# A change to a kernel

A Trainium2 kernel in raw Bass. Each change is traced through the code before it is run; then its result is given, and at the end why.

## The inputs

From the reference program:

~~~python
D_MODEL = 1024
BATCH = 1
SEQ = 256
DEPTH = 2
N_MEM = 256
HEAD_DIM = 64
N_MEM_HEADS = 4
MEM_WIDTH = N_MEM_HEADS * HEAD_DIM
CONV_WIDTH = D_MODEL - MEM_WIDTH
CONV_K = 3
N_Q_HEADS = CONV_WIDTH // HEAD_DIM
N_KV_HEADS = 4
GROUP = N_Q_HEADS // N_KV_HEADS
Q_WIDTH = N_Q_HEADS * HEAD_DIM
KV_WIDTH = N_KV_HEADS * HEAD_DIM
A_PROJ = 3 * CONV_WIDTH + MEM_WIDTH
B_PROJ = Q_WIDTH + MEM_WIDTH
WINDOW = 128
BLOCK = 128
REL_BUCKETS = 32
REL_MAX_DIST = 128
D_FF = ((8 * D_MODEL + 3 * 256 - 1) // (3 * 256)) * 256
N_A = DEPTH // 2
N_B = DEPTH - N_A
EPS = 1e-5
N_MIXERS = 2
N_ML_LAYERS = (DEPTH + 1) // 2
N_NSA_LAYERS = DEPTH // 2
RMS_EPS = 1e-6
LN_EPS = 1e-6
NEG_INF = -1e30
ML_INNER = 2 * D_MODEL
ML_HEADS = 4
ML_DH = ML_INNER // ML_HEADS
ML_CONV = 4
ML_QKV_BLK = 4
ML_NBLK = ML_INNER // ML_QKV_BLK
ML_CHUNK = 64
NSA_HEADS = 16
NSA_GROUPS = 4
NSA_HPG = NSA_HEADS // NSA_GROUPS
NSA_DK = 64
NSA_DV = 64
NSA_INNER = NSA_HEADS * NSA_DV
ROPE_DIM = NSA_DK // 4
def setup_inputs(seed=0):
    out = dict(first_inputs(seed))
    for name, value in second_inputs(seed + 1).items():
        if name != "x":
            out[name + "_2"] = value
    return out
def setup_inputs(seed=0):
    import zlib
    import numpy as np
    out = dict(_drawn_inputs(seed))
    spreads = {}
    factors = {'kv_norm': 3.934,
     'b_sinks': 6.75,
     'mem_norm': 7.967,
     'ml_conv_b_2': 3.077,
     'ml_ln_w_2': 5.395,
     'ml_skip_2': 8.0,
     'nsa_norm_2': 8.0,
     'nsa_b_gate_2': 8.0,
     'nsa_cmp_pe_2': 4.659,
     'final_norm_2': 2.957}
    for name, (base, spread) in spreads.items():
        noise = np.random.default_rng([zlib.crc32(name.encode()), seed]).standard_normal(out[name].shape)
        drawn = base * np.exp(spread * noise) if base else spread * noise
        out[name] = __import__('jax').numpy.asarray(drawn.astype(out[name].dtype))
    for name, factor in factors.items():
        out[name] = (out[name] * factor).astype(out[name].dtype)
    return out
~~~

## The kernel

This version passes the check below. Parts that the changes do not touch are left out, as marked.

~~~python
from contextlib import ExitStack
import numpy as np
import concourse.bass as bass
from concourse import mybir
F32 = mybir.dt.float32
F32R = mybir.dt.float32r
ALU = mybir.AluOpType
ACT = mybir.ActivationFunctionType
AX_X = mybir.AxisListType.X
P = 128
T = 256
D = 1024
KC = D // P
HD = 64
CONV_CH = 6
DFF = 2816
FC = DFF // P
# ... lines 18 to 21 left out
ML_HEADS = 4
ML_CH = 16
# ... lines 24 to 70 left out
FFN_ORDER = [("gu", 0, j) for j in range(4)] + [e for g in range(FG) for e in (
    [("gu", g + 1, j) for j in range(4)] if g + 1 < FG else []) + [("out", 2 * g), ("out", 2 * g + 1)]]
OUT_ORDER = [("out", k) for k in range(KC)]
# ... lines 74 to 82 left out
PB_OUT = _plan(OUT_ORDER, [])
PF1 = _plan(FFN_ORDER, [])
Z_EARLY = (ML_CH - 2, ML_CH - 1)
# ... lines 86 to 92 left out
PM = _plan([("x", c) for c in range(3)] + [("z", c) for c in Z_EARLY] + [("x", c) for c in range(3, ML_CH)]
# ... lines 94 to 108 left out
Y_B = Y_FFN0 + FG
Y_FFN1 = Y_B + 8
# ... lines 111 to 113 left out
S_FFN0, S_FFN1, S_ML = 0, FC, 2 * FC
# ... lines 115 to 118 left out
(Q_A, Q_FFN0, Q_KV, Q_FFN1, Q_FINAL1, Q_ML, Q_NSA, Q_FINAL2) = range(8)
ROW_A, ROW_KV, ROW_ML, ROW_NSA = range(4)
def swa_head(i):
    c, par = i // 2, i % 2
    return 3 * (2 * (c // 3) + par) + c % 3
# ... lines 124 to 130 stand in the diff
            return ctx.enter_context(nc.semaphore(name))
        base = (nc.sbuf_base + 63) // 64 * 64
        room = nc.sbuf_usable_end - base
# ... lines 134 to 139 left out
        def place(name, at, shape, dt=F32):
            return nc.alloc_sbuf_tensor_at(name, shape, dt, offset=base + at)
        def own(name, shape, dt=F32):
            n = int(np.prod(shape[1:])) * 4
            return place(name, region(n), shape, dt)
# ... lines 145 to 148 left out
        hxa_at = region(16384)
        hxa = place("hxa", hxa_at, [P, KC, 2, T], F32R)
        xsq_at = region(8192)
# ... lines 152 to 159 stand in the diff
        cols = own("cols", [P, NCOLS])
        ident = own("ident", [P, P])
        ones = own("ones", [P, P])
        causal = own("causal", [P, P])
        rope = own("rope", [P, 2, T])
        perm = own("perm", [P, P])
        sel4 = own("sel4", [4, 4, P])
        w2 = own("w2", [P, 2, HD])
# ... lines 168 to 176 left out
        nmax = own("nmax", [P, 2, 6])
        sums = own("sums", [P, 3, 6])
        coef = own("coef", [P, 3, 6])
# ... lines 180 to 186 stand in the diff
        B = region(16384)
        C = region(17792)
        Dr = region(16384)
        E = region(16384)
        F = region(12 * 384 * 4)
# ... lines 192 to 196 left out
        gatew = place("gatew", E + 13824, [P, KC, 48])
# ... lines 198 to 209 left out
        x0T = place("x0T", F, [P, KC, T])
        prob = place("prob", C, [P, 3, 800])
        pT = place("pT", C + 9600, [P, 2, 1024])
# ... lines 213 to 226 stand in the diff
        g_n = place("g_n", A + 2048, [4, T])
        g_e = place("g_e", A + 3072, [4, T])
        g_F = place("g_F", A + 4096, [4, T])
# ... lines 230 to 236 left out
        h_t = place("h_t", A + 8192 + 7168, [P, T])
        h_sq = place("h_sq", F, [P, 4, T])
        h_w = place("h_w", F + 4096, [P, 2, 512])
# ... lines 240 to 246 stand in the diff
        blk = place("blk", F, [P, 2, 16, 4, NCMP])
        zs = place("zs", F + 8192, [P, 8, T])
        nq = place("nq", Dr, [P, 8, T])
# ... lines 250 to 269 left out
        ps = ctx.enter_context(nc.psum_tensor("ps", [P, 8, 512], F32))
        def col(name, i=0, n=1, rows=slice(0, P)):
            if name == "final1*ml":
                return gain2[:, i:i + 1]
            a = COLS[name][0] + i
            return cols[rows, a:a + n]
# ... lines 276 to 284 stand in the diff
            sem(n) for n in ("consts_set", "gain2_ready", "gw_ready", "bias_ready"))
        x_ready, sq_ready, sq_added, sq_summed, sumsq_ready, std_ready, rms_ready, rrow_turned = (
            sem(n) for n in ("x_ready", "sq_ready", "sq_added", "sq_summed", "sumsq_ready", "std_ready",
                             "rms_ready", "rrow_turned"))
        x_turned, ssq_ready, std2_ready, rt2_ready, diag_ready, rrow_made, rrow_ready, x1_ready, out_ready = (
            sem(n) for n in ("x_turned", "ssq_ready", "std2_ready", "rt2_ready", "diag_ready", "rrow_made",
                             "rrow_ready", "x1_ready", "out_ready"))
        xg_ready, ms_ready = sem("xg_ready"), sem("ms_ready")
        hi_ready, lo_ready = sem("hi_ready"), sem("lo_ready")
        swamask_landed = sem("swamask_landed")
        silu_ready, prod_ready, yhi_ready, y_ready, acc_done = (
            sem(n) for n in ("silu_ready", "prod_ready", "yhi_ready", "y_ready", "acc_done"))
        gu_done, h_ready, h_turned = (sem(n) for n in ("gu_done", "h_ready", "h_turned"))
        scores_ready, rowmax_ready, exp_ready, coef_ready, probs_ready, probs2_ready = (
# ... lines 299 to 309 stand in the diff
        ml_scored, ml_rows_made, ml_rows_copied, ml_log_decayed, ml_decayed, ml_masked, ml_weighed, v_centred = (
            sem(n) for n in ("ml_scored", "ml_rows_made", "ml_rows_copied", "ml_log_decayed", "ml_decayed",
                             "ml_masked", "ml_weighed", "v_centred"))
        ml_summed, ml_den_ready, ml_squared, ml_sq_summed, ml_var_ready, ml_std_ready, ml_normed, ml_done = (
            sem(n) for n in ("ml_summed", "ml_den_ready", "ml_squared", "ml_sq_summed", "ml_var_ready",
                             "ml_std_ready", "ml_normed", "ml_done"))
        q_turned, rt_ready, q_cos, q_roped = (sem(n) for n in ("q_turned", "rt_ready", "q_cos", "q_roped"))
        n_scored, n_max, n_cmax, n_exp, n_cexp, n_coef, n_sel, n_win, n_cmp, n_turned, n_copied, n_out, n_zeroed = (
            sem(n) for n in ("n_scored", "n_max", "n_cmax", "n_exp", "n_cexp", "n_coef", "n_sel", "n_win", "n_cmp",
                             "n_turned", "n_copied", "n_out", "n_zeroed"))
        glog_done, glog_copied, glog_turned, glog_ready, gexp_ready = (
            sem(n) for n in ("glog_done", "glog_copied", "glog_turned", "glog_ready", "gexp_ready"))
        blk_ready, h1_sum, h1_ready, cmp_sum, cmp_ready = (
            sem(n) for n in ("blk_ready", "h1_sum", "h1_ready", "cmp_sum", "cmp_ready"))
        z_tanh, z_silu = (sem(n) for n in ("z_tanh", "z_silu"))
        dve_chain, act_chain, out_stored = sem("dve_chain"), sem("act_chain"), sem("out_stored")
        def z_of(c):
            if c < 2:
                return zpre[:, c, :]
            return zlo[:, c, :] if c < 8 else zhi[:, c - 8, :]
# ... lines 330 to 337 left out
        class Chain:
            def __init__(self, eng, s):
                self.eng, self.sem, self.n = eng, s, 0
            def __call__(self, ins):
                ins.then_inc(self.sem, 1)
                self.n += 1
                self.eng.wait_ge(self.sem, self.n)
        block = ctx.enter_context(nc.Block())
        @block.sync
        def _(sp):
            sp.dma_start(raw[:, 0, :], stream[0]).then_inc(landed[0], 16)
            sp.dma_start(cols[:], cols_d).then_inc(cols_landed, 16)
            for u in range(1, RAW):
                sp.dma_start(raw[:, u % RAW, :], stream[u]).then_inc(landed[u % RAW], 16)
            def load(u, s):
                sp.wait_ge(wl_ready, u - RAW + 1)
                sp.dma_start(raw[:, s % RAW, :], stream[u]).then_inc(landed[s % RAW], 16)
            load(RAW, RAW)
            sp.dma_start(ident[:], ident_d).then_inc(ident_landed, 16)
            sp.dma_start(x[:], x_d).then_inc(x_landed, 16)
            load(RAW + 1, RAW + 1)
            sp.dma_start(mem[:], memT).then_inc(mem_landed, 16)
# ... lines 360 to 371 left out
        def _(pe):
# ... lines 373 to 378 left out
            def project_to(u, s, bank, free, hx, first=None):
                if free is not None:
                    pe.wait_ge(proj_taken, free)
# ... lines 382 to 390 left out
            def project_tokens(c, hx):
                if c.free:
                    pe.wait_ge(proj_taken, c.free)
# ... lines 394 to 532 left out
            def ffn(plan, f, rnd, y0, hs):
# ... lines 534 to 561 left out
                def group(g, i=None):
# ... lines 563 to 570 left out
                    pe.wait_ge(y_ready, at(y0 + g + 1, 2))
# ... lines 572 to 586 left out
            for j, e in enumerate(A_PRE):
# ... lines 588 to 597 left out
                if e[0] == "V":
                    pe.wait_ge(ident_landed, 16)
# ... lines 600 to 602 left out
            pe.wait_ge(consts_landed, 16 * 6)
# ... lines 604 to 609 left out
            project(PB["q", 0], hxa, 32)
            project(PB["q", 1], hxa)
# ... lines 612 to 641 stand in the diff
                elif c < ML_CH + 2:
                    project(PM["z", c - ML_CH], hxa)
                if c == 2:
# ... lines 645 to 667 stand in the diff
                if h >= 1:
# ... lines 669 to 674 stand in the diff
            pe.matmul(ps[0:36, 3, 0:T], gsel[:], gq[:], start=True, stop=True).then_inc(gsum_ready, 1)
            ml_scores(1)
            project(PM["z", 2], hxa)
            pe.wait_ge(g_ready, 1)
            for st in range(2):
# ... lines 680 to 686 stand in the diff
                pe.wait_ge(ml_weighed, h + 1)
                pe.wait_ge(v_centred, h + 1)
# ... lines 689 to 717 left out
            for h in range(ML_HEADS):
# ... lines 719 to 725 left out
                if h == ML_HEADS - 1:
                    pe.wait_ge(proj_taken, PM["z", Z_LATE - 1].n + 1)
# ... lines 728 to 730 left out
            def rope_turn(r, bank, at):
                e = (("ks", 0), ("ks", 1), ("kw", 0), ("kw", 1))[r] if r < 4 else ("q", r - 4)
                pe.wait_ge(proj_taken, PN[e].n + 1)
                if 2 <= r < 6:
                    pe.wait_ge(q_roped, r - 1)
                src = (ks[:, 0, :], ks[:, 1, :], kw[:, 0, :], kw[:, 1, :])[r] if r < 4 else nq[:, r - 4, :]
                pe.matmul(ps[:, bank, at:at + T], perm[:], src, start=True, stop=True).then_inc(q_turned, 1)
# ... lines 738 to 762 left out
            for j, e in enumerate(N_PRE):
# ... lines 764 to 769 left out
                if j == 2:
                    pe.wait_ge(w1_landed, 16)
# ... lines 772 to 889 left out
        def _(act):
            link = Chain(act, act_chain)
# ... lines 892 to 924 left out
            def highs(hx, gain, turned, banks, lows=None):
                for b in range(4):
# ... lines 927 to 929 left out
                    for k in (2 * b, 2 * b + 1):
                        act.activation(hx[:, k, 0, :], ps[:, banks[b], k % 2 * T:k % 2 * T + T], ACT.Copy,
                                       scale=col(gain, k)).then_inc(hi_ready, 1)
# ... lines 933 to 951 left out
            def exps(t):
# ... lines 953 to 958 left out
                def one(dst, src, j):
                    return act.activation(prob[:, t % 3, dst], src, ACT.Exp, bias=nmax[:, b, j:j + 1],
                                          accum_out=sums[:, t % 3, j:j + 1])
# ... lines 962 to 985 left out
            def ffn(plan, f, q, s0, y0, rnd, gain):
                u0 = plan["gu", 0, 0]
                def ahead_at(u, i):
                    v = u + AHEAD
                    if i is None:
                        split(v)
                        return
                    act.wait_ge(unit_done, 12 * i + (v - RING + 1))
                    act.wait_ge(landed[v % RAW], 64 * i + 16 * (v // RAW + 1))
                    act.activation(wh[:, v % RING, :], raw[:, v % RAW, :], ACT.Copy).then_inc(wh_ready, 1)
                def group(g, i=None):
                    def at(n, per):
                        return n if i is None else per * i + n
                    bank = 4 + 2 * (g % 2)
                    a = u0 + 3 + 6 * g
                    for t in range(2):
                        if t == 0:
                            act.wait_ge(gu_done, at(FG * f + g + 1, 2))
                        else:
                            act.wait_ge(unit_done, at((u0 + 6 * g + 2) if g else u0 + 4, 12))
                        act.activation(f_s[:, t, :], ps[:, bank + t, 0:T], ACT.Silu, scale=rt2[:, q, t:t + 1])\
                            .then_inc(silu_ready, 1)
                    ahead_at(a, i)
                    if g + 1 < FG:
                        ahead_at(a + 1, i)
                        ahead_at(a + 2, i)
                    act.wait_ge(h_turned, at(FG * f + g + 1, 2))
                    act.activation(y[:, 2 * (g % 2):2 * (g % 2) + 2, 0, :],
                                   ps[:, bank, :].rearrange("p (c t) -> p c t", c=2), ACT.Copy).then_inc(yhi_ready, 1)
                    for n in range(3, 6) if g + 1 < FG else ():
                        ahead_at(a + n, i)
                square_sum(q, 0, rnd)
                highs(hxa, gain, rnd, TURNED)
                ahead(u0)
                square_sum(q, 1, rnd)
                root2(q, 0)
                ahead(u0 + 1)
                ahead(u0 + 2)
                act.wait_ge(rt2_ready, q + 1)
                group(0)
                with act.Fori(0, (FG - 3) // 2) as i:
                    group(1, i)
                    group(2, i)
                group(FG - 2)
                group(FG - 1)
                ahead(u0 + 6 * FG - 2)
            for p in range(4):
                act.dma_start(x0T[:, 2 * p:2 * p + 2, :], xT[:, 2 * p:2 * p + 2, :]).then_inc(xT_landed[p], 16)
            split(0)
            act.wait_ge(cols_landed, 16)
# ... lines 1036 to 1045 left out
            for j, e in enumerate(A_PRE):
                if j == 1:
                    act.wait_ge(mem_landed, 16)
# ... lines 1049 to 1077 left out
            for c in range(ML_CH + 3):
                if c < ML_CH:
# ... lines 1080 to 1094 left out
                    elif c >= 3:
                        ahead(PM["x", c].u)
                elif c < ML_CH + 2:
                    ahead(PM["z", c - ML_CH].u)
# ... lines 1099 to 1111 stand in the diff
                    act.activation(xconv[:, c, :], cacc[:], ACT.Silu, bias=col("mlconvb", c)).then_inc(xconv_ready, 1)
# ... lines 1113 to 1120 stand in the diff
            act.wait_ge(g_m, 1)
            act.activation(g_em[:], g_n[:], ACT.Exp, scale=-1.0).then_inc(g_em_ready, 1)
            ahead(PM["z", 2].u)
            ahead(PM["z", 3].u)
            def decays(h):
                act.wait_ge(ml_log_decayed, h + 1)
                act.activation(h_em[:, h % 2, :], ps[:, 2, T:2 * T], ACT.Copy).then_inc(ml_rows_copied, 1)
# ... lines 1128 to 1131 left out
            def gate_silu(c):
                act.wait_ge(proj_taken, PM["z", Z_LATE - 1].n + 1)
                if c >= 2:
                    act.wait_ge(prod_ready, M_ML + c - 1)
                act.activation(z_s[:, c % 2, :], z_of(c), ACT.Silu).then_inc(silu_ready, 1)
# ... lines 1137 to 1165 left out
            for j, e in enumerate(N_PRE):
                ahead_of(PN[e], e)
                if j == 9:
# ... lines 1169 to 1171 left out
                    act.activation(glog[:], ps[0:48, 4, T:2 * T], ACT.Copy).then_inc(glog_copied, 1)
                if j == 11:
# ... lines 1174 to 1176 left out
                    act.activation(gates[:], gates[:], ACT.Exp, scale=-1.0).then_inc(gexp_ready, 1)
            def n_exps(t):
# ... lines 1179 to 1181 left out
                for st in range(2):
                    o = slice(st * P, st * P + P + st * P)
                    for b in range(2):
                        e = act.activation(nprob[:, t % 3, 384 * b + o.start:384 * b + o.stop],
                                           ps[:, 2 * (t % 2) + b, o], ACT.Exp,
                                           bias=nmax[:, t % 2, 2 * b + st:2 * b + st + 1],
                                           accum_out=sums[:, t % 3, 2 * b + st:2 * b + st + 1])
# ... lines 1189 to 1242 left out
        def _(dve):
            link = Chain(dve, dve_chain)
# ... lines 1245 to 1280 left out
            def take_from(u, bank, dst, r, scale=None):
                dve.wait_ge(unit_done, u + 1)
                src = ps[:, bank, 0:T]
# ... lines 1284 to 1294 left out
            def take_tokens(c, dst, r):
# ... lines 1296 to 1299 left out
                mm.then_inc(proj_taken, 1)
# ... lines 1301 to 1303 left out
            def residual(rnd, u_last):
                for p in range(4):
                    o = slice(p % 2 * 512, p % 2 * 512 + 512)
                    if p < 3:
                        dve.wait_ge(acc_done, 3 * rnd + p + 1)
                    else:
                        dve.wait_ge(unit_done, u_last + 1)
                    dve.tensor_tensor(x[:, p // 2, o], x[:, p // 2, o], ps[:, p, :], ALU.add).then_inc(x_ready, 1)
# ... lines 1312 to 1381 left out
                    mm.then_inc(probs_ready, 1)
            def head_low(t):
# ... lines 1384 to 1390 stand in the diff
                    low(v, v + 1 if i is None else 12 * i + (v + 1))
                def group(g, i=None):
                    def at(n, per):
                        return n if i is None else per * i + n
                    bank = 4 + 2 * (g % 2)
                    a = u0 + 3 + 6 * g
                    for t in range(2):
                        dve.wait_ge(silu_ready, at(s0 + 2 * g + t + 1, 4))
                        dve.scalar_tensor_tensor(out=f_h[:, t, :], in0=ps[:, bank + t, T:2 * T],
                                                 scalar=rt2[:, q, t:t + 1], in1=f_s[:, t, :], op0=ALU.mult,
                                                 op1=ALU.mult).then_inc(h_ready, 1)
                    ahead_at(a, i)
                    if g + 1 < FG:
                        ahead_at(a + 1, i)
                        ahead_at(a + 2, i)
                    dve.wait_ge(yhi_ready, at(y0 + g + 1, 2))
                    sl = slice(2 * (g % 2), 2 * (g % 2) + 2)
                    dve.tensor_tensor(y[:, sl, 1, :], ps[:, bank, :].rearrange("p (c t) -> p c t", c=2),
                                      y[:, sl, 0, :].bitcast(F32), ALU.subtract).then_inc(y_ready, 1)
                    for n in range(3, 6) if g + 1 < FG else ():
                        ahead_at(a + n, i)
                residual(rnd, u_last)
                lows_turned(hxa, gain, stage, TURNED)
                ahead(u_last)
                ahead(u0)
                invert2(q)
# ... lines 1417 to 1427 stand in the diff
            dve.memset(ones[:], 1.0).then_inc(consts_set, 1)
            dve.memset(eps[:, 0:1], EPS1)
# ... lines 1430 to 1432 left out
            dve.wait_ge(cols_landed, 16)
            low(0, 1)
            lows(x0T, hxa, "mix0", 0)
            dve.tensor_tensor(gain2[:], col("final1", 0, KC), col("ml", 0, KC), ALU.mult).then_inc(gain2_ready, 1)
            for u in range(1, 4):
                low(u, u + 1)
            def take_a(e):
# ... lines 1440 to 1451 left out
                dve.wait_ge(proj_taken, c.n + 1)
# ... lines 1453 to 1460 left out
            for j, e in enumerate(A_PRE):
# ... lines 1462 to 1464 left out
                if j == 0:
                    dve.wait_ge(ident_landed, 16)
# ... lines 1467 to 1479 left out
            def gate_weights():
                dve.wait_ge(consts_landed, 16 * 6)
                link(dve.tensor_copy(gwh[:], gatew[:]))
                dve.tensor_tensor(gwl[:], gatew[:], gwh[:].bitcast(F32), ALU.subtract).then_inc(gw_ready, 1)
# ... lines 1484 to 1499 left out
            for c in range(2):
                ahead(PB["q", c].u)
                take(PB["q", c], qm[:, c, :], R, scale=SCALE)
# ... lines 1503 to 1509 stand in the diff
            ahead(PF1["out", FC - 1])
            def norm_x(r, rows, done):
                for p in range(4):
                    xh = x[:, p // 2, p % 2 * 512:p % 2 * 512 + 512]
                    dve.scalar_tensor_tensor(out=xh, in0=xh, scalar=r[:, p // 2:p // 2 + 1],
# ... lines 1515 to 1531 stand in the diff
                        dve.scalar_tensor_tensor(out=ms[:], in0=rt2[:, Q_FINAL1, :], scalar=1.0 / D,
                                                 in1=rt2[:, Q_FINAL1, :], op0=ALU.mult, op1=ALU.mult)\
# ... lines 1534 to 1541 left out
                        for k in range(3):
                            take_from(PM["x", k].u, PM["x", k].bank, xpad[:, k, 3:T + 3], Rm)
                        for z in Z_EARLY:
# ... lines 1545 to 1551 stand in the diff
                        dve.wait_ge(xconv_ready, c)
                    link(dve.tensor_scalar(cacc[:], xp[:, 0:T], col("mlconv", c), None, ALU.mult))
                    for tap in (1, 2, 3):
                        e = dve.scalar_tensor_tensor(out=cacc[:], in0=xp[:, tap:tap + T],
                                                     scalar=col("mlconv", ML_CH * tap + c), in1=cacc[:],
                                                     op0=ALU.mult, op1=ALU.add)
                        if tap < 3:
                            link(e)
# ... lines 1560 to 1573 stand in the diff
                    take(PM["z", c - ML_CH - 1], z_of(c - ML_CH - 1), Rm)
            dve.wait_ge(gsum_ready, 1)
            dve.tensor_scalar(g_i[:], ps[0:4, 3, 0:T], col("bif", rows=slice(0, 4)), None, ALU.add)
# ... lines 1577 to 1584 stand in the diff
            link(dve.tensor_tensor(g_n[:], g_n[:], g_e[:], ALU.subtract))
            link(dve.tensor_tensor_scan(g_F[:], g_f[:], g_n[:], 0.0, ALU.mult, ALU.add))
# ... lines 1587 to 1609 left out
            def gated(a, b):
                for c in range(a, b):
                    if c < ML_CH:
                        dve.wait_ge(silu_ready, S_ML + c + 1)
                        if c >= 2:
# ... lines 1615 to 1621 stand in the diff
                        low_part(z_y[:, (c - 1) % 2, :], (c - 1) % 4, Y_ML + c - 1)
                        if c < ML_CH:
# ... lines 1624 to 1627 left out
            for h in range(ML_HEADS):
# ... lines 1629 to 1663 left out
                e.then_inc(ml_normed, 1)
                if h == ML_HEADS - 1:
# ... lines 1666 to 1672 stand in the diff
            residual(4, PM_OUT["out", ML_CH - 1])
            lows_turned(hxa, "nsa", 7, TURNED)
            ahead(PM_OUT["out", ML_CH - 1])
            def rotate(r, bank, at):
                src = (ks[:, 0, :], ks[:, 1, :], kw[:, 0, :], kw[:, 1, :])[r] if r < 4 else nq[:, r - 4, :]
# ... lines 1678 to 1681 left out
                dve.tensor_tensor(dst, dst, rt[:], ALU.add).then_inc(q_roped, 1)
# ... lines 1683 to 1726 left out
            def n_rope(c):
                dve.wait_ge(q_turned, 5 + c)
                dve.wait_ge(q_roped, 4 + c)
                dve.tensor_tensor(rt[:], ps[:, 7, T:2 * T], rope[:, 1, :], ALU.mult).then_inc(rt_ready, 1)
            def n_maxima(t):
# ... lines 1732 to 1734 left out
                dve.tensor_tensor(diag, diag, causal[:].unsqueeze(1).unsqueeze(1).to_broadcast([P, 2, 2, P]), ALU.add)                    .then_inc(dve_chain, 1)
# ... lines 1736 to 1742 left out
                dve.tensor_reduce(nm[:, :, 1], both[:, :, P:384], AX_X, ALU.max, negate=True).then_inc(n_max, 1)
# ... lines 1744 to 1831 left out
        def _(pool):
# ... lines 1833 to 1842 left out
            for dst, src in ((causal[:], causal_d), (rope[:], rope_d), (perm[:], perm_d), (sel4[:], sel_d),
                             (w2[:], w2_d), (gatew[:], gatew_d)):
                pool.dma_start(dst, src).then_inc(consts_landed, 16)
            pool.wait_ge(lo_ready, 8)
            pool.dma_start(swamask[:], swamask_d).then_inc(swamask_landed, 16)
            pool.wait_ge(swamask_landed, 16)
            for h in range(12):
                pool.wait_ge(unit_done, PF0["gu", 0, 0] + 8 + 4 * h)
                pool.dma_start(biasm[:, h, :], bias_d[:, h, :]).then_inc(bias_landed, 16)
                pool.wait_ge(bias_landed, 16 * (h + 1))
# ... lines 1853 to 1861 stand in the diff
                pool.wait_ge(ssq_ready, 2 * Q_FINAL1 + p // 2 + 1)
# ... lines 1863 to 1869 stand in the diff
                pool.wait_ge(xg_ready, 2 * t + 2)
                nc.gpsimd.tensor_scalar(x[:, t, :], x[:, t, :], rt2[:, Q_FINAL1, t:t + 1], None, ALU.mult)\
                    .then_inc(x1_ready, 2)
# ... lines 1873 to 1879 stand in the diff
                d = h_w[:, h % 2, :].rearrange("p (i c) -> p i c", c=T)[:, :, 0:P]
                nc.gpsimd.affine_select(out=d, in_=d, compare_op=ALU.is_ge, fill=0.0, base=0,
# ... lines 1882 to 1885 left out
            pool.dma_start(w1[:], w1_d).then_inc(w1_landed, 16)
            pool.wait_ge(x_ready, 20)
# ... lines 1888 to 1900 left out
            for j in range(4):
                pool.wait_ge(proj_taken, PN[N_PRE[j]].n + 1)
# ... lines 1903 to 1907 left out
            for c in range(1, N_PAIRS):
                pool.wait_ge(proj_taken, PN["q", c].n + 1)
                nc.gpsimd.tensor_tensor(nqr[:, c, :], nq[:, c, :], rope[:, 0, :], ALU.mult).then_inc(q_cos, 1)
                pool.wait_ge(q_cos, c)
                pool.wait_ge(rt_ready, c)
                nc.gpsimd.tensor_tensor(nqr[:, c, :], nqr[:, c, :], rt[:], ALU.add).then_inc(q_roped, 1)
def stream_units(a):
    units = []
    def chunk(w, lo_or_cols):
        cols = np.arange(lo_or_cols, lo_or_cols + P) if np.isscalar(lo_or_cols) else lo_or_cols
        units.append(w[:, cols].reshape(KC, P, P).transpose(1, 0, 2).reshape(P, 1024))
# ... lines 1919 to 1923 left out
    def ffn(i):
        g, u, d = a["w_gate"][i], a["w_up"][i], a["w_down"][i]
        def group(n):
            c = slice(2 * P * n, 2 * P * n + 2 * P)
            gu = np.concatenate([g[:, c], u[:, c]], 1)
            units.extend(gu.reshape(4, 2, P, 512).transpose(0, 2, 1, 3).reshape(4, P, 1024))
        group(0)
        for n in range(FG):
            if n + 1 < FG:
                group(n + 1)
            rows(d, slice(2 * P * n, 2 * P * n + P))
            rows(d, slice(2 * P * n + P, 2 * P * n + 2 * P))
# ... lines 1936 to 1978 left out
def lay_out(a):
# ... lines 1980 to 1984 left out
    def col(v):
        return np.asarray(v).reshape(-1, P).T
# ... lines 1987 to 2022 left out
    rope = np.zeros((P, 2, T), f)
    rope[:, 0] = 1
    perm = np.zeros((P, P), f)
    for b in (0, HD):
        for e in range(8):
            rope[b + e, 0] = rope[b + 8 + e, 0] = np.cos(ang[:, e])
            rope[b + e, 1] = -np.sin(ang[:, e])
            rope[b + 8 + e, 1] = np.sin(ang[:, e])
            perm[b + 8 + e, b + e] = perm[b + e, b + 8 + e] = 1
# ... lines 2032 to 2047 stand in the diff
    w1 = np.asarray(a["nsa_cmp_w1_2"])[0].reshape(2, 16, P, P).transpose(2, 0, 1, 3)
    w2 = np.asarray(a["nsa_cmp_w2_2"])[0].transpose(1, 0, 2)
    return {
        "xT": np.asarray(a["x"])[0].reshape(T, KC, P).transpose(2, 1, 0),
        "x": np.asarray(a["x"])[0].reshape(2, P, D).transpose(1, 0, 2),
# ... lines 2053 to 2059 stand in the diff
    from concourse import bacc
    from concourse.bass_utils import run_bass_kernel_spmd
    arrays = lay_out({k: np.asarray(v) for k, v in inputs.items()})
# ... lines 2063 to 2071 left out
~~~

## The check

Each version is built for the chip and then run in the instruction-level simulator with its race detector on. The run must end, and the outputs must be finite and agree with the reference within bounds. A version can fail by a data race, a semaphore race, a deadlock, NaN or inf, wrong values, a read of memory that it has not written, or a refusal by the build. The simulator fills memory that was never written with NaN and refuses most reads of bytes that still belong to an earlier tile.

## Change 1, to the kernel above

~~~diff
--- before.py
+++ after.py
@@ -124,7 +124,7 @@
 def nsa_head(i):
     c, par = i // 2, i % 2
     return 4 * (2 * (c // 4) + par) + c % 4
-def build(nc, xT, x_d, memT, stream, cols_d, ident_d, causal_d, bias_d, swamask_d, rope_d, perm_d, sel_d, bd_d, wif_d,
+def build(nc, xT, x_d, memT, stream, cols_d, ident_d, causal_d, bias_d, swamask_d, rope_d, perm_d, sel_d, bd_d, mlw_d,
           gsel_d, gatew_d, w1_d, w2_d, rows_d, out):
     with ExitStack() as ctx:
         def sem(name):
@@ -152,8 +152,7 @@
         xsq = place("xsq", xsq_at, [P, KC, T])
         xjunk = place("xjunk", xsq_at, [P, D])
         grow2 = place("grow2", xsq_at + 4096, [P, D])
-        wif = place("wif", xsq_at, [P, 48, 32])
-        gsel = place("gsel", xsq_at + 6144, [96, 36])
+        gw8 = place("gw8", xsq_at + 4096, [P, 2, ML_CH, 32])
         R = own("R", [P, T])
         Rm = own("Rm", [P, T])
         std = own("std", [P, T])
@@ -180,7 +179,7 @@
         esink = own("esink", [P, 3, 2])
         gates = own("gates", [P, 2, 48])
         gcol = own("gcol", [P, 2, 4])
-        vbar = own("vbar", [P, 2])
+        vmean = own("vmean", [P, 2])
         gwh = own("gwh", [P, KC, 48], F32R)
         gwl = own("gwl", [P, KC, 48], F32R)
         A = region(16384)
@@ -213,14 +212,21 @@
         biasm = place("biasm", F, [P, 12, 384])
         swamask = place("swamask", Dr + 4096, [P, 384])
         grow1 = place("grow1", C + 12288, [P, D])
-        bdqk = place("bdqk", A, [P, 2, ML_CH, P])
+        mlw = place("mlw", C, [P, 2112])
+        bdc = mlw[:, 0:192].rearrange("p (m r) -> p m r", r=4)
+        wkr = mlw[:, 192:448].rearrange("p (c s r) -> p c s r", s=4, r=4)
+        wifr = mlw[:, 448:1984].rearrange("p (m j r) -> p m j r", j=8, r=4)
+        blkmask = mlw[:, 1984:2112].rearrange("p (b s) -> p b s", s=4)
+        m4 = place("m4", C + 8448, [P, ML_CH, 4])
+        g8 = place("g8", C + 8704, [P, 3 * ML_CH, 8])
+        mbd = place("mbd", A + 8192, [P, ML_CH, P])
         bdv = place("bdv", F, [P, ML_CH, P])
-        xpad = place("xpad", F + 8192, [P, 3, T + 3])
+        xpad = place("xpad", F + 8192, [P, 4, T + 3])
+        gsel = place("gsel", F + 12352, [64, 36])
         cacc = place("cacc", C + 16384, [P, T])
-        vTc = place("vTc", F + 11328, [P, 2, T])
         xconv = place("xconv", B, [P, ML_CH, T])
         mq = place("mq", C, [P, ML_CH, T])
-        mkk = place("mkk", Dr, [P, ML_CH, T])
+        skipx = place("skipx", Dr, [P, ML_CH, T])
         mvt = place("mvt", E, [P, 2, ML_CH * P])
         g_f = place("g_f", A, [4, T])
         g_i = place("g_i", A + 1024, [4, T])
@@ -240,7 +246,7 @@
         zlo = place("zlo", xsq_at, [P, 8, T])
         zhi = place("zhi", F + 8192, [P, 8, T])
         zpre = place("zpre", F + 16384, [P, 2, T])
-        gq = place("gq", A + 8192 + 3072, [96, T])
+        gq = place("gq", A, [64, T])
         z_s = place("z_s", hxa_at, [P, 2, T])
         z_y = place("z_y", hxa_at + 2048, [P, 2, T])
         w1 = place("w1", B, [P, 2, 16, P])
@@ -276,9 +282,9 @@
         landed = [sem(f"landed{i}") for i in range(RAW)]
         xT_landed = [sem(f"xT_landed{i}") for i in range(4)]
         x_landed, grow1_landed, grow2_landed = sem("x_landed"), sem("grow1_landed"), sem("grow2_landed")
-        mem_landed, cols_landed, ident_landed, consts_landed, bias_landed, bd_landed, wif_landed, w1_landed = (
+        mem_landed, cols_landed, ident_landed, consts_landed, bias_landed, bd_landed, mlw_landed, w1_landed = (
             sem(n) for n in ("mem_landed", "cols_landed", "ident_landed", "consts_landed", "bias_landed", "bd_landed",
-                             "wif_landed", "w1_landed"))
+                             "mlw_landed", "w1_landed"))
         wh_ready, wl_ready, unit_done, proj_taken = (
             sem(n) for n in ("wh_ready", "wl_ready", "unit_done", "proj_taken"))
         consts_set, gain2_ready, gw_ready, bias_ready = (
@@ -299,11 +305,11 @@
             sem(n) for n in ("scores_ready", "rowmax_ready", "exp_ready", "coef_ready", "probs_ready",
                              "probs2_ready"))
         turned, pT_copied, pT2_copied, head_out = (sem(n) for n in ("turned", "pT_copied", "pT2_copied", "head_out"))
-        conv_ready, xconv_ready, qk_ready, qk_copied, vT_ready, vT_copied, vt_ready, vt_copied, skip_ready = (
-            sem(n) for n in ("conv_ready", "xconv_ready", "qk_ready", "qk_copied", "vT_ready", "vT_copied",
-                             "vt_ready", "vt_copied", "skip_ready"))
+        conv_ready, xconv_ready, qk_ready, qk_copied, v_done, vmean_ready, skip_ready, mbd_ready, gw8_ready, gw8_zeroed = (
+            sem(n) for n in ("conv_ready", "xconv_ready", "qk_ready", "qk_copied", "v_done", "vmean_ready",
+                             "skip_ready", "mbd_ready", "gw8_ready", "gw8_zeroed"))
         gsel_landed = sem("gsel_landed")
-        gparts_ready, gq_copied = sem("gparts_ready"), sem("gq_copied")
+        gq_copied = sem("gq_copied")
         gsum_ready, g_negabs, g_ln, g_ready, g_m, g_em_ready, g_turned, gcol_ready = (
             sem(n) for n in ("gsum_ready", "g_negabs", "g_ln", "g_ready", "g_m", "g_em_ready", "g_turned",
                              "gcol_ready"))
@@ -612,30 +618,20 @@
             attend(SWA[0], MEM_B[1], PB, B_FILL, hxa, PB_OUT, Y_B, range(KC))
             ffn(PF1, 1, 2, Y_FFN1, 5)
             turn_x(3, TURNED)
-            def qkv(c):
+            def chunk(c):
                 pe.wait_ge(xconv_ready, c + 1)
                 if c >= 2:
                     pe.wait_ge(qk_copied, c - 1)
-                pe.matmul(ps[:, c % 2, 0:T], bdqk[:, 0, c, :], xconv[:, c, :], start=True, stop=True)
-                pe.matmul(ps[:, c % 2, T:2 * T], bdqk[:, 1, c, :], xconv[:, c, :], start=True, stop=True)\
-                    .then_inc(qk_ready, 1)
-                if c >= 1:
-                    pe.wait_ge(vT_copied, c)
-                pe.matmul(ps[:, 2, 0:T], bdv[:, c, :], xpad[:, c % 3, 3:T + 3], start=True, stop=True)\
-                    .then_inc(vT_ready, 1)
-            def gate_sums(c):
-                pe.wait_ge(qk_copied, c + 1)
-                pe.wait_ge(vT_copied, c + 1)
-                for j, src in enumerate((mq[:, c, :], mkk[:, c, :], vTc[:, c % 2, :])):
-                    mm = pe.matmul(ps[32 * j:32 * j + 32, 3, 0:T], wif[:, ML_CH * j + c, :], src, start=(c == 0),
+                pe.matmul(ps[:, c % 2, 0:T], mbd[:, c, :], xconv[:, c, :], start=True, stop=True).then_inc(qk_ready, 1)
+                if c % 4 == 0 and c:
+                    pe.wait_ge(v_centred, c // 4)
+                for st in range(2):
+                    pe.matmul(ps[:, (2, 7)[st], c % 4 * P:c % 4 * P + P],
+                              xpad[:, c % 4, 3 + st * P:3 + st * P + P], bdv[:, c, :], start=True, stop=True)
+                for j, src in enumerate((xconv[:, c, :], xpad[:, c % 4, 3:T + 3])):
+                    mm = pe.matmul(ps[32 * j:32 * j + 32, 3, 0:T], gw8[:, j, c, :], src, start=(c == 0),
                                    stop=(c == ML_CH - 1))
-                if c == ML_CH - 1:
-                    mm.then_inc(gparts_ready, 1)
-                if c >= 1:
-                    pe.wait_ge(vt_copied, c)
-                for st in range(2):
-                    mm = pe.transpose(ps[:, 7, st * P:st * P + P], vTc[:, c % 2, st * P:st * P + P], ident[:])
-                mm.then_inc(vt_ready, 1)
+                mm.then_inc(v_done, 1)
             for c in range(ML_CH + 3):
                 if c < ML_CH:
                     project(PM["x", c], hxa, 48 if c == 0 else None)
@@ -645,23 +641,21 @@
                     project(PM["z", Z_EARLY[0]], hxa)
                     rrow(ROW_ML, 0)
                     project(PM["z", Z_EARLY[1]], hxa)
-                    pe.wait_ge(bd_landed, 32)
+                    pe.wait_ge(bd_landed, 16)
+                    pe.wait_ge(mbd_ready, 1)
+                    pe.wait_ge(gw8_ready, 1)
+                    pe.wait_ge(proj_taken, PM["z", Z_EARLY[1]].n + 1)
                 if c >= 3:
-                    qkv(c - 3)
-                if c == 3:
-                    pe.wait_ge(wif_landed, 16)
-                    pe.wait_ge(proj_taken, PM["z", Z_EARLY[1]].n + 1)
-                if c >= 4:
-                    gate_sums(c - 4)
-            gate_sums(ML_CH - 1)
+                    chunk(c - 3)
             def ml_scores(h):
+                pe.wait_ge(qk_copied, 4 * h + 4)
                 if h >= 2:
                     pe.wait_ge(ml_weighed, h - 1)
                 for c in range(4):
-                    pe.matmul(ps[:, h % 2, 0:T], mkk[:, 4 * h + c, 0:P], mq[:, 4 * h + c, :], start=(c == 0),
+                    pe.matmul(ps[:, h % 2, 0:T], xconv[:, 4 * h + c, 0:P], mq[:, 4 * h + c, :], start=(c == 0),
                               stop=(c == 3))
                 for c in range(4):
-                    mm = pe.matmul(ps[:, h % 2, T:T + P], mkk[:, 4 * h + c, P:T], mq[:, 4 * h + c, P:T],
+                    mm = pe.matmul(ps[:, h % 2, T:T + P], xconv[:, 4 * h + c, P:T], mq[:, 4 * h + c, P:T],
                                    start=(c == 0), stop=(c == 3))
                 mm.then_inc(ml_scored, 1)
             def ml_rows(h):
@@ -669,6 +663,7 @@
                     pe.wait_ge(ml_rows_copied, h)
                 pe.matmul(ps[:, 2, 0:T], sel4[:, h, :], g_M[:], start=True, stop=True)
                 pe.matmul(ps[:, 2, T:2 * T], sel4[:, h, :], g_em[:], start=True, stop=True).then_inc(ml_rows_made, 1)
+            pe.wait_ge(qk_copied, ML_CH)
             ml_scores(0)
             pe.wait_ge(gq_copied, 1)
             pe.wait_ge(gsel_landed, 16)
@@ -680,7 +675,7 @@
                 mm = pe.transpose(ps[:, 3, T + 4 * st:T + 4 * st + 4], g_g[0:4, st * P:st * P + P], ident[0:4, 0:4])
             mm.then_inc(g_turned, 1)
             project(PM["z", 3], hxa)
-            pe.wait_ge(vt_copied, ML_CH)
+            pe.wait_ge(v_centred, ML_HEADS)
             pe.wait_ge(g_em_ready, 1)
             pe.wait_ge(gcol_ready, 1)
             def ml_values(h):
@@ -1099,13 +1094,14 @@
                 if c >= 3:
                     b = c - 3
                     act.wait_ge(qk_ready, b + 1)
-                    act.activation(mq[:, b, :], ps[:, b % 2, 0:T], ACT.Copy)
-                    act.activation(mkk[:, b, :], ps[:, b % 2, T:2 * T], ACT.Copy).then_inc(qk_copied, 1)
-                    act.wait_ge(vT_ready, b + 1)
-                    if b >= 2:
-                        act.wait_ge(vt_ready, b - 1)
-                    act.activation(vTc[:, b % 2, :], ps[:, 2, 0:T], ACT.Copy).then_inc(vT_copied, 1)
-                    act.activation(xconv[:, b, :], xconv[:, b, :], ACT.Copy, scale=col("skip", b))\
+                    act.activation(mq[:, b, :], ps[:, b % 2, 0:T], ACT.Copy).then_inc(qk_copied, 1)
+                    if b % 4 == 3:
+                        act.wait_ge(v_done, b + 1)
+                        for st in range(2):
+                            act.activation(mvt[:, st, 512 * (b // 4):512 * (b // 4) + 512], ps[:, (2, 7)[st], :],
+                                           ACT.Copy, scale=-1.0 / 512, accum_out=vmean[:, st:st + 1])\
+                                .then_inc(vmean_ready, 1)
+                    act.activation(skipx[:, b, :], xconv[:, b, :], ACT.Copy, scale=col("skip", b))\
                         .then_inc(skip_ready, 1)
                 if c < ML_CH:
                     act.wait_ge(conv_ready, c + 1)
@@ -1113,8 +1109,8 @@
             for c in range(2):
                 act.wait_ge(proj_taken, PM["z", c].n + 1)
                 act.activation(z_of(c), z_of(c), ACT.Silu).then_inc(silu_ready, 1)
-            act.wait_ge(gparts_ready, 1)
-            act.activation(gq[:], ps[0:96, 3, 0:T], ACT.Copy).then_inc(gq_copied, 1)
+            act.wait_ge(v_done, ML_CH)
+            act.activation(gq[:], ps[0:64, 3, 0:T], ACT.Copy).then_inc(gq_copied, 1)
             act.wait_ge(g_negabs, 1)
             link(act.activation(g_e[:], g_n[:], ACT.Exp))
             act.activation(g_e[:], g_e[:], ACT.Ln, bias=eps[0:4, 2:3]).then_inc(g_ln, 1)
@@ -1384,7 +1380,7 @@
                 kind, layer, i = TASKS[t]
                 c = i // 2 + (6 if kind == "mem" else 0)
                 low_part(ps[:, 6, 0:T], c, Y_OF_PAIR[t // 2])
-            def ffn(plan, f, q, s0, y0, rnd, u_last, gain, stage, between=None):
+            def ffn(plan, f, q, s0, y0, rnd, u_last, gain, stage, between, later=None):
                 u0 = plan["gu", 0, 0]
                 def ahead_at(u, i):
                     v = u + AHEAD
@@ -1417,11 +1413,12 @@
                 ahead(u0 + 1)
                 ahead(u0 + 2)
                 group(0)
-                if between is not None:
-                    between()
+                between()
                 with dve.Fori(0, (FG - 3) // 2) as i:
                     group(1, i)
                     group(2, i)
+                if later is not None:
+                    later()
                 group(FG - 2)
                 group(FG - 1)
                 ahead(u0 + 6 * FG - 2)
@@ -1503,7 +1500,20 @@
             def take_b(e):
                 take(PB[e], qm[:, e[1], :], R, scale=SCALE)
             attend(SWA[0], MEM_B[1], PB, B_FILL, take_b, PB_OUT)
-            ffn(PF1, 1, Q_FFN1, S_FFN1, Y_FFN1, 2, PB_OUT["out", 7], "ffn1", 5)
+            def score_weights():
+                dve.wait_ge(mlw_landed, 16)
+                link(dve.tensor_tensor(wkr, wkr, bdc[:, 0:ML_CH, :].unsqueeze(2).to_broadcast([P, ML_CH, 4, 4]), ALU.mult))
+                link(dve.tensor_reduce(m4[:], wkr, AX_X, ALU.add))
+                dve.tensor_tensor(mbd[:].rearrange("p c (b s) -> p c b s", s=4),
+                                  blkmask.unsqueeze(1).to_broadcast([P, ML_CH, 32, 4]),
+                                  m4[:].unsqueeze(2).to_broadcast([P, ML_CH, 32, 4]), ALU.mult).then_inc(mbd_ready, 1)
+            def gate_sum_weights():
+                link(dve.tensor_tensor(wifr, wifr, bdc.unsqueeze(2).to_broadcast([P, 3 * ML_CH, 8, 4]), ALU.mult))
+                link(dve.tensor_reduce(g8[:], wifr, AX_X, ALU.add))
+                dve.wait_ge(gw8_zeroed, 1)
+                dve.tensor_tensor(gw8[:, 0, :, 0:8], g8[:, 0:ML_CH, :], g8[:, ML_CH:2 * ML_CH, :], ALU.add)
+                dve.tensor_copy(gw8[:, 1, :, 0:8], g8[:, 2 * ML_CH:3 * ML_CH, :]).then_inc(gw8_ready, 1)
+            ffn(PF1, 1, Q_FFN1, S_FFN1, Y_FFN1, 2, PB_OUT["out", 7], "ffn1", 5, score_weights, gate_sum_weights)
             dve.wait_ge(gain2_ready, 1)
             residual(3, PF1["out", FC - 1])
             lows_turned(hxa, "final1*ml", 6, TURNED)
@@ -1515,17 +1525,16 @@
                                              in1=rows[:, p % 2 * 512:p % 2 * 512 + 512], op0=ALU.mult,
                                              op1=ALU.mult).then_inc(done, 1)
             def centre(h):
-                v = mvt[:, :, 512 * h:512 * h + 512]
-                link(dve.tensor_reduce(vbar[:], v, AX_X, ALU.add))
-                link(dve.tensor_scalar(vbar[:], vbar[:], -1.0 / 512, None, ALU.mult))
                 for st in range(2):
-                    e = dve.tensor_scalar(v[:, st, :], v[:, st, :], vbar[:, st:st + 1], None, ALU.add)
+                    dve.wait_ge(vmean_ready, 2 * h + st + 1)
+                    v = mvt[:, st, 512 * h:512 * h + 512]
+                    e = dve.tensor_scalar(v, ps[:, (2, 7)[st], :], vmean[:, st:st + 1], None, ALU.add)
                 e.then_inc(v_centred, 1)
-            for b in range(3):
+            for b in range(4):
                 dve.memset(xpad[:, b, 0:3], 0.0)
             for c in range(ML_CH + 4):
                 if c < ML_CH:
-                    xp = xpad[:, c % 3, :]
+                    xp = xpad[:, c % 4, :]
                     ch = PM["x", c]
                     if c == 0:
                         invert2(Q_FINAL1)
@@ -1545,7 +1554,8 @@
                             take(PM["z", z], z_of(z), Rm)
                     elif c >= 3:
                         ahead(ch.u)
-                        dve.wait_ge(vT_ready, c - 2)
+                        if c >= 4:
+                            dve.wait_ge(v_done, c - 3)
                         take_from(ch.u, ch.bank, xp[:, 3:T + 3], Rm)
                     dve.wait_ge(proj_taken, ch.n + 1)
                     if c >= 1:
@@ -1560,14 +1570,8 @@
                     e.then_inc(conv_ready, 1)
                     if c < 2:
                         ahead(PM["z", Z_EARLY[c]].u)
-                if c >= 4:
-                    b = c - 4
-                    dve.wait_ge(vt_ready, b + 1)
-                    dve.tensor_copy(mvt[:, :, b * P:(b + 1) * P],
-                                    ps[:, 7, 0:T].rearrange("p (s v) -> p s v", s=2)).then_inc(vt_copied, 1)
-                    if b % 4 == 3 and b < ML_CH - 1:
-                        dve.wait_ge(vt_copied, b + 1)
-                        centre(b // 4)
+                if c >= 3 and (c - 3) % 4 == 3:
+                    centre((c - 3) // 4)
                 if ML_CH <= c < ML_CH + 2:
                     ahead(PM["z", c - ML_CH].u)
                 if ML_CH < c <= ML_CH + 2:
@@ -1577,8 +1581,6 @@
             link(dve.tensor_scalar(g_f[:], ps[32:36, 3, 0:T], col("bif", rows=slice(32, 36)), None, ALU.add))
             link(dve.tensor_scalar(g_n[:], g_f[:], -1.0, None, ALU.mult))
             dve.tensor_tensor(g_n[:], g_n[:], g_f[:], ALU.min).then_inc(g_negabs, 1)
-            dve.wait_ge(vt_copied, ML_CH)
-            centre(ML_HEADS - 1)
             dve.wait_ge(g_ln, 1)
             link(dve.tensor_scalar(g_n[:], g_f[:], 0.0, None, ALU.min))
             link(dve.memset(g_f[:], 1.0))
@@ -1615,7 +1617,7 @@
                             dve.wait_ge(y_ready, Y_ML + c - 1)
                         if c % 4 == 0:
                             dve.wait_ge(ml_done, c // 4 + 1)
-                        dve.tensor_tensor(z_y[:, c % 2, :], z_of(c) if c < 2 else z_s[:, c % 2, :], xconv[:, c, :],
+                        dve.tensor_tensor(z_y[:, c % 2, :], z_of(c) if c < 2 else z_s[:, c % 2, :], skipx[:, c, :],
                                           ALU.mult)\
                             .then_inc(prod_ready, 1)
                     if c >= 1:
@@ -1666,7 +1668,7 @@
                     gated(9, 10)
                     dve.wait_ge(ml_normed, h + 1)
                     dve.wait_ge(skip_ready, ML_CH)
-                    xc = xconv[:, 4 * h:4 * h + 4, :]
+                    xc = skipx[:, 4 * h:4 * h + 4, :]
                     dve.tensor_tensor(xc, xc, h_sq[:], ALU.add).then_inc(ml_done, 1)
             gated(10, ML_CH + 1)
             dve.wait_ge(x1_ready, 4)
@@ -1853,9 +1855,9 @@
                 nc.gpsimd.tensor_tensor(biasm[:, h, :], biasm[:, h, :], swamask[:], ALU.add).then_inc(bias_ready, 1)
             pool.wait_ge(x_ready, 12)
             pool.dma_start(grow1[:], rows_d[0]).then_inc(grow1_landed, 16)
-            pool.wait_ge(x_ready, 16)
-            pool.dma_start(bdqk[:], bd_d[:, 0:2]).then_inc(bd_landed, 16)
-            pool.dma_start(bdv[:], bd_d[:, 2]).then_inc(bd_landed, 16)
+            pool.dma_start(mlw[:], mlw_d).then_inc(mlw_landed, 16)
+            pool.dma_start(bdv[:], bd_d).then_inc(bd_landed, 16)
+            nc.gpsimd.memset(gw8[:], 0.0).then_inc(gw8_zeroed, 1)
             pool.wait_ge(grow1_landed, 16)
             pool.wait_ge(x_turned, 16)
             for p in range(4):
@@ -1863,7 +1865,6 @@
                 xh = x[:, p // 2, p % 2 * 512:p % 2 * 512 + 512]
                 nc.gpsimd.tensor_tensor(xh, xh, grow1[:, p % 2 * 512:p % 2 * 512 + 512], ALU.mult).then_inc(xg_ready, 1)
             pool.wait_ge(ssq_ready, 2 * Q_ML + 2)
-            pool.dma_start(wif[:], wif_d).then_inc(wif_landed, 16)
             pool.dma_start(gsel[:], gsel_d).then_inc(gsel_landed, 16)
             pool.wait_ge(rt2_ready, Q_FINAL1 + 1)
             for t in range(2):
@@ -1873,7 +1874,7 @@
             def skip(h):
                 pool.wait_ge(skip_ready, ML_CH)
                 pool.wait_ge(ml_normed, h + 1)
-                xc = xconv[:, 4 * h:4 * h + 4, :]
+                xc = skipx[:, 4 * h:4 * h + 4, :]
                 nc.gpsimd.tensor_tensor(xc, xc, h_sq[:], ALU.add).then_inc(ml_done, 1)
             for h in range(ML_HEADS):
                 pool.wait_ge(ml_decayed, h + 1)
@@ -2032,16 +2033,19 @@
     sel = np.zeros((4, 4, P), f)
     for h in range(4):
         sel[h, h] = 1
-    bd = np.zeros((P, 3, ML_CH, P), f)
-    for m, name in enumerate(("ml_w_q_2", "ml_w_k_2", "ml_w_v_2")):
-        w = np.asarray(a[name])[0].reshape(ML_CH, 32, 4, 4)
-        for b in range(32):
-            bd[4 * b:4 * b + 4, m, :, 4 * b:4 * b + 4] = w[:, b].transpose(2, 0, 1)
-    wif = np.zeros((P, 48, 32), f)
-    w = np.asarray(a["ml_w_if_2"])[0].reshape(48, P, 8).transpose(1, 0, 2)
-    wif[:, :, 0:8] = w
-    gsel = np.zeros((96, 36), f)
-    for part in range(3):
+    bd = np.zeros((P, ML_CH, P), f)
+    w = np.asarray(a["ml_w_v_2"])[0].reshape(ML_CH, 32, 4, 4)
+    for b in range(32):
+        bd[4 * b:4 * b + 4, :, 4 * b:4 * b + 4] = w[:, b].transpose(2, 0, 1)
+    qkv = np.stack([np.asarray(a[n])[0].reshape(ML_CH, 32, 4, 4) for n in ("ml_w_q_2", "ml_w_k_2", "ml_w_v_2")])
+    bdc = qkv.transpose(2, 4, 0, 1, 3).reshape(P, 3 * ML_CH * 4)
+    wkr = np.repeat(qkv[1].transpose(1, 0, 3, 2).reshape(32, 1, -1), 4, 1).reshape(P, -1)
+    w = np.asarray(a["ml_w_if_2"])[0].reshape(3, ML_CH, 32, 4, 8)
+    wifr = np.repeat(w.transpose(2, 0, 1, 4, 3).reshape(32, 1, -1), 4, 1).reshape(P, -1)
+    own = np.repeat(np.repeat(np.eye(32, dtype=f), 4, 0), 4, 1)
+    mlw = np.concatenate([bdc, wkr, wifr, own], 1)
+    gsel = np.zeros((64, 36), f)
+    for part in range(2):
         for m in range(4):
             gsel[32 * part + m, m] = gsel[32 * part + 4 + m, 32 + m] = 1
     gatew = np.asarray(a["nsa_w_in_2"])[0][:, 3584:3632].reshape(KC, P, 48).transpose(1, 0, 2)
@@ -2053,7 +2057,7 @@
         "memT": np.asarray(a["mem"])[0].reshape(T, KC, P).transpose(2, 1, 0),
         "stream": stream_units(a), "cols": cols, "ident": np.eye(P, dtype=f),
         "causal": np.where(j <= q, 0, NEG).astype(f), "bias": bias, "swamask": np.where(ok, 0, NEG).astype(f),
-        "rope": rope, "perm": perm, "sel": sel, "bd": bd, "wif": wif, "gsel": gsel, "gatew": gatew, "w1": w1, "w2": w2,
+        "rope": rope, "perm": perm, "sel": sel, "bd": bd, "mlw": mlw, "gsel": gsel, "gatew": gatew, "w1": w1, "w2": w2,
         "rows": np.stack([np.broadcast_to(np.asarray(a[n]), (P, D)) for n in ("final_norm", "final_norm_2")]),
     }
 def kernel(**inputs):
~~~

### Trace

1. Hunks in order.
- `wif`/`gsel` leave `xsq_at`; `gw8` takes xsq_at+4096..8192. `vbar` becomes `vmean`, same size.
- C: `mlw` 0..8448, `m4` ..8704, `g8` ..10240. A: `mbd` 8192..16384, `gq` 0..1024. F: `xpad` has 4 slots, 8192..12336; `gsel` 12352..12496. Dr: `skipx` replaces `mkk`.
- Semaphores `mlw_landed`, `v_done`, `vmean_ready`, `mbd_ready`, `gw8_ready`, `gw8_zeroed` come in; `vT_*`, `vt_*`, `gparts_ready`, `wif_landed` go.
- PE: `qkv`/`gate_sums` become `chunk`, on banks c%2, 2, 7, 3; scores use `xconv` against `mq`.
- ACT: `mq` copy, a mean through `accum_out` every fourth chunk, `skipx`.
- DVE: weight folding inside FFN1, `centre` reads PSUM, slot wait on `v_done`.
- Pool: loads moved up to x_ready 12, `gw8` memset. Host: new `bd`, `mlw`, 64-row `gsel`.

2. Algebra. The old `bd` put w[c,b,o,i] at partition 4b+i, column 4b+o. `qkv.transpose(2, 4, 0, 1, 3)` gives bdc[4b+i, 16m+c, o], the same element. `wkr` is (b, c, i, o), so s is the key input and r is o. Product and sum over r give m4[4b+i,c,s] = Σ_o wq[o,i]·wk[o,s]. With lhsT `mbd`, output row s is Σ_i M[i,s]x[i], and the dot product with `xconv` is q·k. Key tokens remain the stationary side. `wifr` is (b, m, c, j, o); its fold is Σ_o wif·w_m[o,i]. q and k both take `xconv` and are added; v takes `xpad`. That is the old sum in two parts, and `gsel` with `range(2)` matches. Columns 192+256+1536+128 = 2112. Dictionary order sel, bd, mlw, gsel matches the `build` arguments.

3. Shapes. `blkmask.unsqueeze(1)` and `m4[:].unsqueeze(2)` both broadcast to [P,16,32,4], three free dims, like the existing causal add to [P,2,2,P]. Reductions give [P,16,4] and [P,48,8], matching `m4` and `g8`. All operands are SBUF from partition 0, so no quadrant mismatch arises. `gw8` columns 8..31 come from the memset, and `gw8_zeroed` precedes the writes to 0..7.

4. Do the folding steps see finished inputs? `mlw_landed` 16 precedes `wkr`; each in-place multiply and reduce is under `link`, which waits. The second function changes `wifr` only, and `bdc` stays intact for it. `gw8_ready` sits on the copy after the add, both on the strictly FIFO VectorE queue; the PE waits for it.

5. Do early loads destroy live bytes? x_ready 12 follows the residual of the B mixer, whose sums needed `prob`, `pT` and `biasm`. Thus C and F attention data are finished. `grow1` at C+12288 is above `g8`. The first `mq` write at C needs qk_ready 1, behind `mbd_ready` and `gw8_ready`, so `mlw` is finished. `xjunk` ends at xsq_at+4096, where `gw8` begins. `grow2` shares those bytes; its load is left out. FFN1's operands `f_s`, `f_h` are placed on left-out lines, so whether one lies in A+8192.. cannot be read here. The printed lines show no such conflict.

6. Removed `x_ready 16` on Pool: the x multiply still waits `x_turned` 16 and the `ssq_ready` of Q_FINAL1, both after residual 3 if four turns count per round; the loads themselves no longer need it.

7. PE start. At c=2 it waits bd_landed 16 (one DMA now), `mbd_ready`, `gw8_ready` and the takes of z14, z15. DVE's takes of x0..2 and the early z need projections already issued and `Rm`, whose row PE's `rrow(ROW_ML, 0)` makes ahead of these waits. There is no circle. The waits now also protect banks 2, 3 and 7 before chunk 0.

8. Slot ring. DVE c=3 fills slot 3 unguarded: nothing used it, and the memset writes columns 0:3, the take 3:T + 3. c=4 waits v_done 1, chunk 0 finished with slot 0. c=15 waits v_done 12, chunk 11 and slot 3. `v_done` is on the last gate matmul, and matmuls complete in program order, so it covers the value matmuls too. Chunk c's read of `xpad` is covered by xconv_ready c+1, which follows the conv.

9. Can the `v_centred` ring lock? c=6: PE projects x6 and runs chunk 3, needing xconv_ready 4 and qk_copied 2, both past. ACT b=3 waits qk_ready 4 and v_done 4, then reads banks 2 and 7. DVE takes x6, issues conv 6, then centre(0) waits vmean_ready 1 and 2. ACT's later conv_ready 7 is already raised before centre. PE chunk 4 at c=7 waits v_centred 1. c=14: same with chunk 11 and centre(2). c=18: chunk 15, b=15 in ACT's range 19, centre(3) in DVE's range 20. Then z1 is taken, releasing ACT's silu wait. No cycle appears.

10. PSUM collision? ScalarE and VectorE reading one bank × quadrant at once is an error, as the Trainium skill's PSUM page says. `vmean_ready` 2h+1 comes after ACT has left bank 2; DVE reads 2 while ACT reads 7, then 7 after 2h+2. PE refills only after `v_centred`. Reuse of `vmean` at b=7 needs v_done 8, which needs v_centred 1. ACT's dump into `mvt` is ordered before DVE's final values by `vmean_ready`. The mean sums −v/512 over 512 columns, the old bias.

11. Flags. Value matmuls start and stop singly in disjoint columns, so cleared bits in banks 2 and 7 harm nothing. Bank 3's two accumulations are in quadrants 0 and 1, each with its own start.

12. After the loop. PE waits qk_copied 16 before scores reuse bank 0. ACT waits v_done 16 before `gq`. `g_f` overlays `gq` only after gsum_ready. `v_centred` 4 clears banks 2 and 7 before `ml_rows`. z4..7 over `gw8` and z12 over `gsel` come after the gate matmuls. `xconv` is no longer scaled in place, so scores see it unscaled; both skip adders and `gated` use `skipx`. Its bytes in Dr next receive `nq`, taken by DVE after `gated`; some other users of Dr are left out.

13. `between` became required; the PF0 call is left out. The printed PF1 call was the one that relied on the default, and now supplies both functions.

14. Weighing. Nothing printed fails. The riskiest access is the shared reading of banks 2 and 7, closed by `dve.wait_ge(vmean_ready, 2 * h + st + 1)` and `pe.wait_ge(v_centred, c // 4)`. The remaining doubt is `mbd` written into A during FFN1, and `skipx` living longer in Dr. The forecast is a pass.

Verdict before the run: it passes the check (chance of passing: 77 in 100).

### Result

The version passed the check. It also gave the right result on a Trainium2 chip.

## Why change 1 passed

A near version read memory that it had not written, or went out of bounds:

~~~text
RuntimeError: Attempt to read data for sbuf tensor wkr_112 (id: 69) accessed memory that's potentially conflicting with
  - mlw_115 (line 141, 
~~~

From that version to this one:

~~~diff
--- before.py
+++ after.py
@@ -213,12 +213,11 @@
         swamask = place("swamask", Dr + 4096, [P, 384])
         grow1 = place("grow1", C + 12288, [P, D])
-        mlw_at = C
-        bdc = place("bdc", mlw_at, [P, 3, ML_CH, 4])
-        wkr = place("wkr", mlw_at + 768, [P, ML_CH, 4, 4])
-        wifr = place("wifr", mlw_at + 1792, [P, 3 * ML_CH, 8, 4])
-        blkmask = place("blkmask", mlw_at + 7936, [P, 32, 4])
-        mlw = place("mlw", mlw_at, [P, 2112])
-        m4 = place("m4", mlw_at + 8448, [P, ML_CH, 4])
-        g8 = place("g8", mlw_at + 8704, [P, 3 * ML_CH, 8])
+        mlw = place("mlw", C, [P, 2112])
+        bdc = mlw[:, 0:192].rearrange("p (m r) -> p m r", r=4)
+        wkr = mlw[:, 192:448].rearrange("p (c s r) -> p c s r", s=4, r=4)
+        wifr = mlw[:, 448:1984].rearrange("p (m j r) -> p m j r", j=8, r=4)
+        blkmask = mlw[:, 1984:2112].rearrange("p (b s) -> p b s", s=4)
+        m4 = place("m4", C + 8448, [P, ML_CH, 4])
+        g8 = place("g8", C + 8704, [P, 3 * ML_CH, 8])
         mbd = place("mbd", A + 8192, [P, ML_CH, P])
         bdv = place("bdv", F, [P, ML_CH, P])
@@ -1504,13 +1503,12 @@
             def score_weights():
                 dve.wait_ge(mlw_landed, 16)
-                link(dve.tensor_tensor(wkr[:], wkr[:], bdc[:, 0].unsqueeze(2).to_broadcast([P, ML_CH, 4, 4]), ALU.mult))
-                link(dve.tensor_reduce(m4[:], wkr[:], AX_X, ALU.add))
+                link(dve.tensor_tensor(wkr, wkr, bdc[:, 0:ML_CH, :].unsqueeze(2).to_broadcast([P, ML_CH, 4, 4]), ALU.mult))
+                link(dve.tensor_reduce(m4[:], wkr, AX_X, ALU.add))
                 dve.tensor_tensor(mbd[:].rearrange("p c (b s) -> p c b s", s=4),
-                                  blkmask[:].unsqueeze(1).to_broadcast([P, ML_CH, 32, 4]),
+                                  blkmask.unsqueeze(1).to_broadcast([P, ML_CH, 32, 4]),
                                   m4[:].unsqueeze(2).to_broadcast([P, ML_CH, 32, 4]), ALU.mult).then_inc(mbd_ready, 1)
             def gate_sum_weights():
-                link(dve.tensor_tensor(wifr[:], wifr[:], bdc[:].rearrange("p m c r -> p (m c) r").unsqueeze(2)
-                                       .to_broadcast([P, 3 * ML_CH, 8, 4]), ALU.mult))
-                link(dve.tensor_reduce(g8[:], wifr[:], AX_X, ALU.add))
+                link(dve.tensor_tensor(wifr, wifr, bdc.unsqueeze(2).to_broadcast([P, 3 * ML_CH, 8, 4]), ALU.mult))
+                link(dve.tensor_reduce(g8[:], wifr, AX_X, ALU.add))
                 dve.wait_ge(gw8_zeroed, 1)
                 dve.tensor_tensor(gw8[:, 0, :, 0:8], g8[:, 0:ML_CH, :], g8[:, ML_CH:2 * ML_CH, :], ALU.add)
~~~

The easiest place to break was the packed load at C. One DMA fills `mlw`, and four differently shaped operands are then read from its bytes. In this version `bdc`, `wkr`, `wifr` and `blkmask` are slices of the `mlw` tensor itself, for example `wkr = mlw[:, 192:448].rearrange(...)`, so the bytes are read under the name that wrote them. `dve.wait_ge(mlw_landed, 16)` orders the reads after the load.

The near version placed `wkr` at `mlw_at + 768` as a tensor of its own and then `mlw` over the same bytes. The DMA wrote `mlw`, and VectorE read `wkr[:]`. The message names this pair: reading tensor `wkr_112` touched memory potentially conflicting with `mlw_115`. The rule comes from the message and from the check's description above: the simulator refuses most reads under one tensor name of bytes that still belong to another. The byte addresses were the same in both versions: 192·4 = 768, 448·4 = 1792, 1984·4 = 7936. So the values on a chip would likely have been right; the near version's chip result is not run.

The shared PSUM reads also hold: `dve.wait_ge(vmean_ready, 2 * h + st + 1)` keeps VectorE off a bank until ScalarE has left it, and `pe.wait_ge(v_centred, c // 4)` holds the refill. This version passed the check and ran correctly on a chip.

The trace in hindsight. The forecast was right. Steps 8 to 10 closed the slot ring and the PSUM banks, and step 4 closed the order of load and fold. However, steps 2 to 4 checked the packed layout, its shapes and `mlw_landed`, but never asked whether the four operands are read under the name that the DMA wrote. That is the fault the near version had, and the slices of `mlw` close it. Steps 5 and 12 left open whether `mbd` in A, `grow2` beside `gw8` and `skipx` in Dr meet other users on left-out lines, and step 13 left the PF0 call open; the pass settles these for the check, and the chip run gave the right result.

To carry over. When one DMA fills a packed buffer that several operands read, check that each operand is a slice or rearranged view of the tensor that the DMA wrote, not a separate tensor placed on the same bytes, as well as that the wait and the offsets agree.
